# A change to a kernel

A Trainium2 kernel in raw Bass. Each change is traced through the code before it is run; then its result is given, and at the end why.

## The inputs

From the reference program:

~~~python
D_MODEL = 1024
BATCH = 1
SEQ = 256
DEPTH = 2
CHUNK = 64
DN_HEADS = 8
DN_DK = 128
DN_DV = 128
DN_WIDTH = DN_HEADS * DN_DK
CONV_K = 4
SA_HEADS = 8
SA_HD = 128
SA_WIDTH = SA_HEADS * SA_HD
IDX_HEADS = 8
IDX_HD = 64
TOPK_MAX = 256
Q_BLOCK = 128
XA_HEADS = 4
XA_HD = 256
XA_WIDTH = XA_HEADS * XA_HD
N_MEM = 256
ROPE_THETA = 500000.0
ROPE_DIV = 4
D_FF = ((8 * D_MODEL // 3 + 255) // 256) * 256
N_BRANCH = 3
NORM_EPS = 1e-6
IN_SIZES = (DN_WIDTH, DN_WIDTH, DN_HEADS * DN_DV, DN_HEADS * DN_DV, DN_HEADS, DN_HEADS,
            SA_WIDTH, SA_WIDTH, SA_WIDTH, IDX_HEADS * IDX_HD, IDX_HD, IDX_HEADS,
            XA_WIDTH, N_BRANCH * D_MODEL)
N_IN = sum(IN_SIZES)
GRID_W = 64
CTX_LEN = 256
N_EVEN = (DEPTH + 1) // 2
N_ODD = DEPTH // 2
N_MOD = 6
EPS = 1e-6
ROPE_BASE = 10000.0
POOL_WINDOWS = (2, 4, 8, 16)
POOL_GROUP = D_MODEL // 16
POOL_WIDTH = POOL_GROUP * len(POOL_WINDOWS)
DIFF_HEAD_DIM = 64
DIFF_V_DIM = 2 * DIFF_HEAD_DIM
MLA_HEADS = D_MODEL // 128
def setup_inputs(seed=0):
    out = dict(first_inputs(seed))
    for name, value in second_inputs(seed + 1).items():
        if name != "x":
            out[name + "_2"] = value
    return out
def setup_inputs(seed=0):
    import zlib
    import numpy as np
    out = dict(_drawn_inputs(seed))
    spreads = {}
    factors = {'norm_mem': 5.749,
     'dn_norm': 3.416,
     'mod_b_2': 2.856,
     'pool_scale_2': 2.674,
     'q_norm_g_2': 5.73,
     'kv_norm_g_2': 4.273}
    for name, (base, spread) in spreads.items():
        noise = np.random.default_rng([zlib.crc32(name.encode()), seed]).standard_normal(out[name].shape)
        drawn = base * np.exp(spread * noise) if base else spread * noise
        out[name] = __import__('jax').numpy.asarray(drawn.astype(out[name].dtype))
    for name, factor in factors.items():
        out[name] = (out[name] * factor).astype(out[name].dtype)
    return out
~~~

## The kernel

This version passes the check below. Parts that the changes do not touch are left out, as marked.

~~~python
import math
from contextlib import ExitStack
import numpy as np
import concourse.bass as bass
from concourse import mybir
F32 = mybir.dt.float32
I32 = mybir.dt.int32
F32R = mybir.dt.float32r
ACT = mybir.ActivationFunctionType
ALU = mybir.AluOpType
AXX = mybir.AxisListType.X
P = 128
# ... lines 13 to 20 left out
SAH = 8
# ... lines 22 to 26 left out
DH = 6
# ... lines 28 to 31 left out
RING = 6
# ... lines 33 to 52 left out
assert all(n >= min(T, 2 * T // (r + 1)) for r, n in enumerate(ROWS))
TILES = tuple((r, j, ROWS_AT[r] + P * j, min(P, ROWS[r] - P * j)) for r in range(NE) for j in range((ROWS[r] + P - 1) // P))
TILE_AT = tuple(next(n for n, x in enumerate(TILES) if x[0] == r) for r in range(NE))
# ... lines 56 to 58 left out
def rotation(pairs):
    r = np.zeros((P, P), np.float32)
    for out_row, in_row, sign in pairs:
        r[in_row, out_row] = sign
    return r
def make_consts():
# ... lines 65 to 67 left out
    c["ident"] = np.eye(P, dtype=np.float32)
# ... lines 69 to 114 left out
    at, off = {}, 0
    for name, a in parts.items():
        at[name] = (off, a.shape[1])
        off += a.shape[1]
    return np.ascontiguousarray(np.concatenate(list(parts.values()), axis=1)), at
def make_consts_2():
# ... lines 121 to 123 left out
    row, col = (t // 64).astype(np.float32), (t % 64).astype(np.float32)
    inv = (np.float32(10000.0) ** (-np.arange(16, dtype=np.float32) / 16)).astype(np.float32)
    ang = np.zeros((P, T), np.float32)
    for r in range(P):
        ang[r] = (row if r % 64 < 32 else col) * inv[r % 16]
# ... lines 129 to 148 left out
        self.banks = [ctx.enter_context(nc.psum_tensor(f"bank{b}", [P, 512], F32)) for b in range(BANKS)]
# ... lines 150 to 160 left out
    def at(self, stage, tag):
        return self.sem(stage), self.value(stage, tag)
# ... lines 163 to 171 left out
class Engine:
    def __init__(self, counts, eng, name):
        self.c, self.eng, self.name = counts, eng, name
        self.latest = None
    def count(self, stage=None, tag=None, by=1):
        stage = stage or f"{self.name}_step"
        n = self.c.advance(stage, by)
        if tag is not None:
# ... lines 180 to 189 left out
class Tensor(Engine):
    def __init__(self, counts, eng):
        super().__init__(counts, eng, "tensor")
        self.fills, self.turn, self.bank = [1] * BANKS, 0, None
        self.in_turn = BANKS
    def take(self, tag, bank=None):
        if bank is None:
            bank, self.turn = self.turn, (self.turn + 1) % self.in_turn
        held = self.fills[bank]
        self.fills[bank] += 1
        self.c.found[("bank", tag)] = (bank, self.fills[bank])
        self.bank = self.c.banks[bank]
        return self.c.sem(f"bank_read{bank}"), held
    def filled(self, tag):
        return self.count(f"bank_full{self.c.found[('bank', tag)][0]}", tag)
class Stream:
# ... lines 206 to 208 left out
    def add(self, name, source, n, width=SLAB, first=0, split=False):
        self.phases[name] = (source, self.total, n, width, first)
# ... lines 211 to 218 left out
    source, g0, _, _, _ = stream.phases["moe"]
    sync.wait_ge(*c.at("experts_ranked", "all"))
    for r in range(NE):
        at = sync.value_load(slab_of[0:1, r:r + 1], min_val=0, max_val=EXPERT_SLABS * (NE - 1))
# ... lines 223 to 229 left out
def load_stream(sync, stream, ring, c):
    for name, (source, g0, n, width, first) in stream.phases.items():
        if name == "moe":
            continue
        def load(i, slot, before):
            if before is not None:
                sync.wait_ge(c.sem(f"slab_done{slot}"), before)
            index = bass.ds(i, 1)
            sync.dma_start(ring[:, slot, 0:width], source[index].rearrange("a p n -> p (a n)"))\
# ... lines 239 to 252 left out
def gemm_tensor(te, stream, name, ring, tag, rhs, cols, tiles=KT):
    _, g0, n, _, _ = stream.phases[name]
# ... lines 255 to 280 left out
    _, g0, _, _, _ = stream.phases[name]
# ... lines 282 to 294 left out
    _, g0, n, _, _ = stream.phases[name]
# ... lines 296 to 311 left out
    ps = te.bank
    for i in range(tiles):
        last = te.c.nc.tensor.matmul(ps[:, 0:cols], k["ones"], squares[:, i, 0:cols],
                                     start=i == 0, stop=i == tiles - 1)
    last.then_inc(*te.filled(tag))
def norm_scalar(sc, tag, src, squares, root, tiles, cols):
    nc = sc.c.nc
    if sc.last_norm is not None:
# ... lines 320 to 323 left out
    ps = sc.c.bank(tag)
    nc.scalar.activation(root[:, 0:cols], ps[:, 0:cols], ACT.Sqrt, bias=sc.eps[:, 0:1], scale=1.0 / (tiles * P)).then_inc(*sc.emptied(tag))
    sc.last_norm = tag
def norm_vector(ve, tag, src, gain, root, out, tiles, cols, streams=None):
# ... lines 328 to 331 left out
    parts = [(slice(0, cols), gain, None)] if streams is None else streams
    for at, g, _ in parts:
# ... lines 334 to 336 left out
    if streams is not None:
        ins.then_inc(*ve.count())
        ve.eng.wait_ge(*ve.last())
        for at, _, shift in parts:
# ... lines 341 to 343 left out
def raw_high(sc, tag, src, gain, high, i, after):
    sc.eng.wait_ge(*after)
    sc.c.nc.scalar.activation(high[:, i, :], src[:, i, :], ACT.Copy, scale=gain[:, i:i + 1]).then_inc(*sc.count("raw_high", (tag, i)))
# ... lines 347 to 361 left out
        last = ve.c.nc.vector.tensor_tensor(low[:, i, :], hn[:, i, :], high[:, i, :], ALU.subtract)
# ... lines 363 to 366 left out
    ps = te.bank
    for i in range(tiles):
        last = te.c.nc.tensor.matmul(ps[:, 0:cols], k["ones"], squares[:, i, 0:cols], start=i == 0, stop=i == tiles - 1)
# ... lines 370 to 377 left out
def mean_scalar(sc, tag, root, tiles):
    sc.eng.wait_ge(*sc.c.full(tag))
    sc.c.nc.scalar.activation(root, sc.c.bank(tag)[:, 0:T], ACT.Sqrt, bias=sc.eps[:, 0:1], scale=1.0 / (tiles * P))\
# ... lines 381 to 385 left out
def square_pairs(sc, tag, src, squares, ready=None):
# ... lines 387 to 389 left out
        last = sc.c.nc.scalar.activation(squares[:, 2 * j:2 * j + 2, :], src[:, 2 * j:2 * j + 2, :], ACT.Square)
# ... lines 391 to 395 left out
def shifted_tiles(sc, tag, normed, shift, out, first=0, end=KT):
# ... lines 397 to 404 left out
def token_sums(te, k, tag, squares, heads, tiles, bank=None):
    te.eng.wait_ge(*te.take(("sums", tag), bank))
    ps = te.bank
    for p in range(tiles):
        for h in range(heads):
            n = 2 * (heads * p + h)
            last = te.c.nc.tensor.matmul(ps[:, n:n + 2], squares[:, h, p * P:(p + 1) * P], k["ones"][:, 0:2], start=True, stop=True)
    last.then_inc(*te.filled(("sums", tag)))
def token_spread(te, k, tag, values, heads, tiles, per_bank, js=None, bank=None):
    te.eng.wait_ge(*te.c.at("inverse", tag))
    for j in js or range(heads // per_bank):
        te.eng.wait_ge(*te.take(("spread", tag, j), bank))
        ps = te.bank
        for i in range(per_bank):
            for p in range(tiles):
                n = 2 * (heads * p + per_bank * j + i)
                last = te.c.nc.tensor.matmul(ps[:, (tiles * i + p) * P:(tiles * i + p + 1) * P], values[:, n:n + 1].to_broadcast([P, P]),
                                             k["ident"], start=True, stop=True)
        last.then_inc(*te.filled(("spread", tag, j)))
def token_root(sc, tag, values, n, scale):
    sc.eng.wait_ge(*sc.c.full(("sums", tag)))
    sc.c.nc.scalar.activation(values[:, 0:n], sc.c.bank(("sums", tag))[:, 0:n], ACT.Sqrt, bias=sc.eps[:, 0:1], scale=scale)\
        .then_inc(*sc.emptied(("sums", tag)))
# ... lines 428 to 446 stand in the diff
        tiles = x["turn"]
        te.eng.wait_ge(*te.take((tag, "turned", u)))
        ps = te.bank
        for j, (sub, kt) in enumerate(tiles):
            last = nc.tensor.transpose(ps[:, j * P:(j + 1) * P], P_of(u)[:, sub, kt * P:(kt + 1) * P], ident)
        last.then_inc(*te.filled((tag, "turned", u)))
    def out(u):
        x = units[u]
        te.eng.wait_ge(*te.c.empty((tag, "turned", u)))
        te.eng.wait_ge(*te.take((tag, "mixed", u)))
        ps = te.bank
        for col, pairs in x["out"](PT_of(u)):
            for j, (lhsT, rhs) in enumerate(pairs):
# ... lines 460 to 467 stand in the diff
            turned(u - 2)
        if 0 <= u - 3 < n:
            out(u - 3)
ATT_BUF = 3
def att_vector(ve, tag, units, P_of, mx, sm, scale, combine=None, kept=None, beside=None, after=0):
    nc = ve.c.nc
    n = len(units)
    def front(u):
        x = units[u]
        s, nk, subs = P_of(u), x["nk"], x["subs"]
        if x["mask"] is None:
            at = 0
            for b, bank in enumerate(x["logits"]):
                ve.eng.wait_ge(*ve.c.full((tag, "logits", u, b)))
                src = ve.c.bank((tag, "logits", u, b))[:, 0:512].rearrange("p (s k) -> p s k", s=len(bank))[:, :, 0:nk]
                ins = nc.vector.tensor_reduce(mx[:, u % ATT_BUF, at:at + len(bank)], src, AXX, ALU.max)
                at += len(bank)
            ins.then_inc(*ve.count())
            ve.eng.wait_ge(*ve.last())
            nc.vector.tensor_scalar(mx[:, u % ATT_BUF, 0:subs], mx[:, u % ATT_BUF, 0:subs], -scale, None,
# ... lines 488 to 491 left out
        at = 0
        for b, bank in enumerate(x["logits"]):
            ve.eng.wait_ge(*ve.c.full((tag, "logits", u, b)))
            ps = ve.c.bank((tag, "logits", u, b))
            m = len(bank)
            src = ps[:, 0:512].rearrange("p (s k) -> p s k", s=m)[:, :, 0:nk]
            ins = nc.vector.scalar_tensor_tensor(out=s[:, at:at + m, 0:nk], in0=src, scalar=scale,
                                                 in1=x["mask"].unsqueeze(1).to_broadcast([P, m, nk]),
                                                 op0=ALU.mult, op1=ALU.add)
            ins.then_inc(*ve.emptied((tag, "logits", u, b)))
            at += m
        ve.eng.wait_ge(*ve.last())
        nc.vector.tensor_reduce(mx[:, u % ATT_BUF, 0:subs], s[:, 0:subs, 0:nk], AXX, ALU.max).then_inc(*ve.count())
        ve.eng.wait_ge(*ve.last())
        nc.vector.tensor_scalar(mx[:, u % ATT_BUF, 0:subs], mx[:, u % ATT_BUF, 0:subs], -1.0, None,
                                        ALU.mult).then_inc(*ve.count("maxed", (tag, u)))
    def back(u):
        x = units[u]
        s, nk, subs = P_of(u), x["nk"], x["subs"]
        if x["mask"] is None:
            for b in range(len(x["logits"])):
                ve.eng.wait_ge(*ve.c.empty((tag, "logits", u, b)))
        else:
            ve.eng.wait_ge(*ve.c.at("exped", (tag, u)))
        if combine is not None:
            first, second = kept[:, u:u + 1], sm[:, u % ATT_BUF, 1:2]
            nc.vector.reciprocal(second, second).then_inc(*ve.count())
            ve.eng.wait_ge(*ve.last())
            nc.vector.scalar_tensor_tensor(out=second, in0=second, scalar=first, in1=combine, op0=ALU.mult, op1=ALU.mult).then_inc(*ve.count())
            ve.eng.wait_ge(*ve.last())
            nc.vector.scalar_tensor_tensor(out=s[:, 0, 0:nk], in0=s[:, 1, 0:nk], scalar=second, in1=s[:, 0, 0:nk],
                                           op0=ALU.mult, op1=ALU.add).then_inc(*ve.count("probs", (tag, u)))
            return
        r = sm[:, u % ATT_BUF, 0:subs]
        nc.vector.reciprocal(r, r).then_inc(*ve.count())
        ve.eng.wait_ge(*ve.last())
        for j in range(subs):
            ins = nc.vector.tensor_scalar(s[:, j, 0:nk], s[:, j, 0:nk], r[:, j:j + 1], None, ALU.mult)
        ins.then_inc(*ve.count("probs", (tag, u)))
    for u in range(n + 1 + after):
        if u < n:
            front(u)
        if 1 <= u <= n:
# ... lines 535 to 541 stand in the diff
        x = units[u]
        sc.eng.wait_ge(*sc.c.at("maxed", (tag, u)))
        if x["mask"] is None:
            if u >= ATT_BUF:
                sc.eng.wait_ge(*sc.c.full((tag, "turned", u - ATT_BUF)))
            at = 0
            for b, bank in enumerate(x["logits"]):
                ps = sc.c.bank((tag, "logits", u, b))[:, 0:512].rearrange("p (s k) -> p s k", s=len(bank))
                for i in range(len(bank)):
                    total = sm[:, u % ATT_BUF, at:at + 1] if kept is None or at else kept[:, u:u + 1]
                    ins = nc.scalar.activation(P_of(u)[:, at, 0:x["nk"]], ps[:, i, 0:x["nk"]], ACT.Exp, scale=scale,
                                               bias=mx[:, u % ATT_BUF, at:at + 1], accum_out=total)
                    at += 1
                ins.then_inc(*sc.emptied((tag, "logits", u, b)))
            return
        for j in range(x["subs"]):
            ins = nc.scalar.activation(P_of(u)[:, j, 0:x["nk"]], P_of(u)[:, j, 0:x["nk"]], ACT.Exp,
                                       bias=mx[:, u % ATT_BUF, j:j + 1], accum_out=sm[:, u % ATT_BUF, j:j + 1])
        ins.then_inc(*sc.count("exped", (tag, u)))
    def turned(u):
        x = units[u]
        sc.eng.wait_ge(*sc.c.full((tag, "turned", u)))
        ps = sc.c.bank((tag, "turned", u))
        if u >= ATT_BUF:
            sc.eng.wait_ge(*sc.c.full((tag, "mixed", u - ATT_BUF)))
        w = len(x["turn"]) * P
        nc.scalar.activation(PT_of(u)[:, 0:w], ps[:, 0:w], ACT.Copy).then_inc(*sc.emptied((tag, "turned", u)))
    def out(u):
        sc.eng.wait_ge(*sc.c.full((tag, "mixed", u)))
        ps = sc.c.bank((tag, "mixed", u))
# ... lines 572 to 579 stand in the diff
        if 0 <= u - 2 < n:
            turned(u - 2)
        if 0 <= u - 3 < n:
            out(u - 3)
def rounded_tensor(te, stream, name, rounded):
    _, g0, _, _, _ = stream.phases[name]
    s0 = stream.split[name]
    nc, c = te.c.nc, te.c
    high, low = rounded
    def products(q, turn, pairs, ready=None, summed=None, used=True):
        slot, g = (s0 + q) % 3, g0 + q
        te.eng.wait_ge(c.sem(f"slab_done{g % RING}"), turn + (g // RING + 1))
        for out, kk, xh, xl, start, stop in pairs:
            if ready:
                te.eng.wait_ge(*ready(kk))
            wh, wl = high[:, slot, kk * P:(kk + 1) * P], low[:, slot, kk * P:(kk + 1) * P]
            nc.tensor.matmul(out, wh, xh, start=start, stop=False, skip_group_check=True)
            nc.tensor.matmul(out, wl, xh, start=False, stop=False, skip_group_check=True)
# ... lines 598 to 603 left out
def round_high(sc, stream, name, ring, high, own=False):
    _, g0, _, width, _ = stream.phases[name]
    s0 = stream.split[name]
    nc, c = sc.c.nc, sc.c
    def step(q, turn):
# ... lines 609 to 612 left out
        nc.scalar.activation(high[:, s % 3, 0:width], ring[:, g % RING, 0:width], ACT.Copy).then_inc(c.sem("high_ready"), 1)
    return step
def round_low(eng, stream, name, ring, rounded, subtract):
    _, g0, _, width, _ = stream.phases[name]
# ... lines 617 to 619 left out
    def step(q, turn):
        g, s = g0 + q, s0 + q
        eng.eng.wait_ge(c.sem("high_ready"), turn * RING + (s + 1))
        subtract(low[:, s % 3, 0:width], ring[:, g % RING, 0:width], high[:, s % 3, 0:width], ALU.subtract)\
# ... lines 624 to 631 left out
def split_gemm_tensor(te, stream, name, tag, rounded, x, cols=T, part=None, ready=None, tiles=KT):
    _, g0, n, _, _ = stream.phases[name]
# ... lines 634 to 639 left out
    turns = loops(end) if first == 0 and ready is None else 0
# ... lines 641 to 656 left out
    _, g0, n, _, _ = stream.phases[name]
# ... lines 658 to 688 left out
def ffn_tensor(te, stream, name, tag, rounded, x, hidden, steps, raw=None, ready=None, normed=None, between=None, hook=None):
# ... lines 690 to 694 left out
    def gate_up(q, turn, bank, x=x):
# ... lines 696 to 742 left out
def ffn_scalar(sc, stream, name, tag, ring, high, silu, steps, raw=None, hook=None):
# ... lines 744 to 789 left out
    sc.latest = ("silu_ready", s0 + steps)
# ... lines 791 to 859 left out
def tiles_of(r):
    return [(n, j, at, rows) for n, (rank, j, at, rows) in enumerate(TILES) if rank == r]
# ... lines 862 to 871 left out
def experts_tensor(te, stream, rounded, picked, acted, hid, rows_out, spots, ident):
    _, g0, _, _, _ = stream.phases["moe"]
# ... lines 874 to 895 left out
    def turned(r, n, turn):
        te.eng.wait_ge(c.sem("moe_hidden"), turn * 2 + (MOE_CHUNKS * r + n + 1))
        for _, j, at, rows in tiles_of(r):
            ps = c.banks[4 + 2 * ((r + n) % 2) + j]
            for f in range(2):
                last = nc.tensor.transpose(ps[:, f * P:f * P + rows], acted[0:rows, (r + n) % 2, j, f * P:(f + 1) * P], ident[0:rows, 0:rows])
# ... lines 902 to 917 left out
    def scatter(r):
        te.eng.wait_ge(c.sem("moe_rows"), r + 1)
        pairs = [(part, n, j, rows) for n, j, at, rows in tiles_of(r) for part in range(2)]
        for i in range(KT):
            out = c.banks[i // 2][:, T * (i % 2):T * (i % 2 + 1)]
            for m, (part, n, j, rows) in enumerate(pairs):
                last = mm(out, rows_out[part][0:rows, j, i * P:(i + 1) * P], spots[0:rows, n, :], start=m == 0, stop=m == len(pairs) - 1)
# ... lines 925 to 938 left out
def experts_scalar(sc, stream, ring, high, acted, hid, rows_out, row_w):
    _, g0, _, _, _ = stream.phases["moe"]
# ... lines 941 to 950 left out
        for _, j, at, rows in tiles_of(r):
# ... lines 952 to 956 left out
        for _, j, at, rows in tiles_of(r):
# ... lines 958 to 960 left out
    def rows_high(r):
# ... lines 962 to 964 left out
        for n, j, at, rows in tiles_of(r):
            for half in range(2):
                last = nc.scalar.activation(rows_out[0][0:rows, j, 512 * half:512 * (half + 1)], c.banks[2 * j + half][0:rows, :],
                                            ACT.Copy, scale=row_w[0:rows, n:n + 1])
# ... lines 969 to 989 left out
    _, g0, _, _, _ = stream.phases["moe"]
# ... lines 991 to 1000 left out
        for _, j, at, rows in tiles_of(r):
# ... lines 1002 to 1006 left out
        for _, j, at, rows in tiles_of(r):
# ... lines 1008 to 1013 left out
        for n, j, at, rows in tiles_of(r):
# ... lines 1015 to 1052 left out
        last = nc.vector.memset(c.banks[b][:, 0:2], 0.0).then_inc(*ve.emptied(("moe", b)))
def tile_of(a, i):
    return a[:, bass.ds(i, 1), :].rearrange("p a t -> p (a t)")
def program(nc, dram, known):
    ctx = ExitStack()
    c = Counts(nc, ctx, known)
    with ctx:
# ... lines 1060 to 1081 left out
        arena = sb("arena", [P, 33 * T + 28 * T + 8 * 2048 + 1536])
        A = arena[:, 0:33 * T].rearrange("p (k t) -> p k t", t=T)
        Bq = arena[:, 33 * T:61 * T].rearrange("p (k t) -> p k t", t=T)
        W = arena[:, 61 * T:]
# ... lines 1086 to 1098 left out
        sm = lambda o, n: small[:, 256 + o:256 + o + n]
        beta, gneg, y0, y1, y2, gate = sm(0, 16), sm(16, 8), sm(24, 16), sm(40, 16), sm(56, 16), sm(72, 16)
        graw, gexp, bexp, iw = sm(88, 64), sm(152, 64), sm(216, 16), sm(232, 16)
        mx = sm(248, 6).rearrange("p (a b) -> p a b", b=2)
        smx = sm(254, 6).rearrange("p (a b) -> p a b", b=2)
        m8 = sm(264, 8)
        nrm = sm(272, 48)
        C = W[:, 0:24 * T].rearrange("p (k t) -> p k t", t=T)
# ... lines 1107 to 1132 left out
        even_w = (rounded("even_w_high", 23808, 3, SLAB), rounded("even_w_low", 26880, 3, SLAB))
        even_x = (rounded("even_x_high", 8192, KT, 2 * T), rounded("even_x_low", 4096, KT, 2 * T))
        merged_x = (rounded("merged_high", w_at + 14848, KT, T), rounded("merged_low", w_at + 12800, KT, T))
        branches = (A[:, 24:32, :], Bq[:, 16:24, :], C[:, 0:8, :])
        branch_tmp = W[:, 12288:12800].rearrange("p (a t) -> p a t", a=2)
        gates_w = (rounded("gates_w_high", w_at + 2048, 3, SLAB), rounded("gates_w_low", w_at + 5120, 3, SLAB))
        hidden = (rounded("hidden_high", 18432, 2, T), rounded("hidden_low", 18944, 2, T))
        ffn_x = [(rounded(f"ffn_x_high{s}", at, KT, T), rounded(f"ffn_x_low{s}", at + 2048, KT, T))
                 for s, at in enumerate((19456, 24576))]
        silu = arena[:, 23552:24064].rearrange("p (a t) -> p a t", a=2)
        exact = arena[:, 24064:24576].rearrange("p (a t) -> p a t", a=2)
        mtmp = W[:, 0:512].rearrange("p (a t) -> p a t", a=2)
        P_of = lambda u: att_p[:, u % 3]
        PT_of = lambda u: att_t[:, u % 3]
        T2 = 2 * T
        def room(at, tiles, cols):
            return arena[:, at:at + tiles * cols].rearrange("p (k t) -> p k t", t=cols)
        H, hn2, sq2 = room(0, KT, T2), room(4096, KT, T2), room(8192, KT, T2)
# ... lines 1151 to 1161 stand in the diff
        Zo, cqn, ckvn = room(12288, 7, T2), room(15872, 4, T), room(16896, 2, T2)
        QN, KV = room(17920, 12, T), room(20992, 16, T2)
        att_p3 = arena[:, 4096:7168].rearrange("p (r s k) -> p r s k", r=3, s=2)
        att_t3 = arena[:, 15872:17408].rearrange("p (r k) -> p r k", r=3)
        cq_x = (rounded("cq_high", 29184, 4, T), rounded("cq_low", 15872, 4, T))
        ckv_x = (rounded("ckv_high", 30208, 2, T2), rounded("ckv_low", 16896, 2, T2))
        out_w = (rounded("odd_out_w_high", 12288, 3, SLAB), rounded("odd_out_w_low", 29184, 3, SLAB))
        vtok3 = arena[:, 8192:12288].rearrange("p (a n) -> p a n", a=4)
        def placed(name, at, *shape):
            return nc.alloc_sbuf_tensor_at(name, [P, *shape], F32R, offset=at)
        late_x = (placed("late_x_high", squares_at, KT, T), placed("late_x_low", hn_at, KT, T))
        latent_x = (placed("latent_high", hn_at, KT, T), rounded("latent_low", 17920, KT, T))
        n_rows = ROWS_AT[NE]
        xtok = (placed("xtok_high", x_at, 2, D), placed("xtok_low", squares_at, 2, D))
        rows_out = (placed("rows_high", x_at, 2, D), placed("rows_low", squares_at, 2, D))
        hid = (placed("hid_high", hn_at, 2, 2, 2, P), placed("hid_low", hn_at + 4096, 2, 2, 2, P))
        picked = (rounded("picked_high", 4096, KT, n_rows), rounded("picked_low", 4096 + KT * n_rows, KT, n_rows))
        moe_at = 4096 + 2 * KT * n_rows
# ... lines 1180 to 1183 left out
        acted = arena[:, act_at:act_at + 1024].rearrange("p (a j n) -> p a j n", a=2, j=2)
        scr = arena[:, act_at:act_at + 1024]
# ... lines 1186 to 1190 left out
        kept = arena[:, act_at + 1024:act_at + 1024 + 256]
        five, ranked = kept[:, 0:40].rearrange("p (v e) -> p v e", v=5), kept[:, 40:80].rearrange("p (v r) -> p v r", v=5)
        chosen, key, rank_of = kept[:, 80:96], kept[:, 96:104], kept[:, 104:112]
        row_w = kept[:, 112:112 + len(TILES)]
        slab_of = kept[:, 128:136].bitcast(I32)
# ... lines 1196 to 1203 left out
        first_sums, head_eps = small[:, 240:264], small[:, 264:288]
        mx2 = small[:, 504:510].rearrange("p (a b) -> p a b", b=2)
        smx2 = small[:, 510:516].rearrange("p (a b) -> p a b", b=2)
        mod = lambda l, n, s: mods[:, l, 8 * n:8 * n + 8, s]
        both = lambda a, s: slice(0, T) if s == 0 else slice(T, T2)
        def diff_units():
            units = []
            for s in range(2):
                k0, nk = (0, T2) if s == 0 else (T, T)
                for p in range(NP2):
                    for h in range(DH):
                        q = slice(s * T + p * P, s * T + (p + 1) * P)
                        units.append(dict(
                            logits=[[(0, nk, [(Z[64 * j:64 * j + 64, 2 + h, q], Z[64 * j:64 * j + 64, 8 + h, k0:k0 + nk])])]
                                    for j in range(2)],
                            nk=nk, subs=2, mask=None, turn=[(0, kt) for kt in range(nk // P)],
                            out=lambda pt, h=h, nk=nk, k0=k0: [
                                (0, [(vtok2[:, k0 // P + kt, h * P:(h + 1) * P], pt[:, kt * P:(kt + 1) * P])
                                     for kt in range(nk // P)])],
                            dst=(Z[:, 2 + h, q], P)))
            return units
        def latent_units():
            units = []
            for p in range(NP2):
                for h in range(MH):
                    q, r = slice(p * P, (p + 1) * P), slice(64 * (h % 2), 64 * (h % 2) + 64)
                    units.append(dict(
                        logits=[[(0, T2, [(QN[:, h, q], KV[:, h, :]), (QN[r, 8 + h // 2, q], Zo[r, 6, :])])]],
                        nk=T2, subs=1, mask=None, turn=[(0, kt) for kt in range(4)],
# ... lines 1233 to 1235 left out
            return units
# ... lines 1237 to 1254 left out
        stream.add("uq", dram["w_uq"], 12, width=512, split=True)
        stream.add("ukv", dram["w_ukv"], 16, width=256, split=True)
# ... lines 1257 to 1260 left out
        def sa_units(l):
            units = []
            for p in range(NP2):
                for h in range(0, SAH, 2):
                    nk = P * (p + 1)
                    units.append(dict(
                        logits=[[((i * 256), nk, [(Bq[:, h + i, p * P:(p + 1) * P], Bq[:, SAH + h + i, 0:nk])])
# ... lines 1268 to 1274 left out
            return units
        def xa_units(l):
            units = []
            for p in range(NP2):
                for h in range(0, XAH, 2):
                    units.append(dict(
                        logits=[[(i * 256, T, [(C[:, 2 * (h + i) + d, p * P:(p + 1) * P], C[:, 8 + 2 * (h + i) + d, :])
# ... lines 1282 to 1288 left out
            return units
# ... lines 1290 to 1298 left out
        def _(pool):
# ... lines 1300 to 1308 left out
            for dst, name in ((H[:, :, T:T2], "ctx"), (rope[:, :, :].rearrange("p a t -> p (a t)"), "tables2"),
# ... lines 1310 to 1317 left out
        def _(pe):
            te = Tensor(c, pe)
            ident, mm = k["ident"], nc.tensor.matmul
# ... lines 1321 to 1323 left out
            def turn_mods(n):
                pe.wait_ge(*c.at("mods_row", n))
                for i in range(MOD_COLS // P):
                    at = 2 * (n * (MOD_COLS // P) + i)
                    if n % MOD_GROUPS < MODS_ALONE:
                        last = nc.tensor.transpose(mod_bank[:, at:at + 2], mrow[0:2, n % 2, i * P:(i + 1) * P], ident[0:2, 0:2])
# ... lines 1330 to 1332 left out
            def mixed_mod(l, name, q):
# ... lines 1334 to 1341 left out
                for j in range(4):
                    for a, rounded_w in enumerate(gates_w):
# ... lines 1344 to 1359 left out
            for l in range(DEPTH):
# ... lines 1361 to 1380 left out
                for p in range(NP2):
                    last = nc.tensor.transpose(ps[:, p * P:(p + 1) * P], A[:, 32, p * P:(p + 1) * P], ident)
# ... lines 1383 to 1395 left out
                for j, m in enumerate(("upto", "after", "chunk0", "chunk1")):
# ... lines 1397 to 1401 left out
                for g in range(4):
                    p, h0 = g // 2, 4 * (g % 2)
                    for name, at in (("ktok", 8), ("vtok", 16)):
                        pe.wait_ge(*te.take((name, l, g)))
                        ps = te.bank
                        for i in range(4):
                            last = nc.tensor.transpose(ps[:, i * P:(i + 1) * P], A[:, at + h0 + i, p * P:(p + 1) * P], ident)
# ... lines 1409 to 1425 left out
                for g in range(4):
# ... lines 1427 to 1430 left out
                    for i in range(4):
                        last = nc.tensor.transpose(ps[:, i * P:(i + 1) * P], Pl[:, 4 * g + i, :], ident)
                    last.then_inc(*te.filled(("x0", l, g)))
                for lev in range(1, 6):
                    for g in range(4):
# ... lines 1436 to 1445 left out
                        if lev > 1:
                            pe.wait_ge(*te.take(("turn", l, lev, g)))
                            ps = te.bank
                            for i in range(4):
                                last = nc.tensor.transpose(ps[:, i * P:(i + 1) * P], X[:, 4 * g + i, :], ident)
# ... lines 1451 to 1473 left out
                def rope_product(j):
# ... lines 1475 to 1484 left out
                    for i, m in enumerate(mats):
# ... lines 1486 to 1532 left out
                def sparse_values(j):
# ... lines 1534 to 1537 left out
                    for i in range(4):
                        last = nc.tensor.transpose(ps[:, i * P:(i + 1) * P], Bq[:, 16 + h0 + i, kt * P:(kt + 1) * P], ident)
# ... lines 1540 to 1556 left out
                att_tensor(te, k, ("sa", l), sa_units(l), P_of, PT_of, ident)
                pe.wait_ge(*c.at("late_split", (l, 3)))
                split_gemm_tensor(te, stream, f"xq{l}", l, mem_w, late_x)
                for j in range(4):
# ... lines 1561 to 1564 left out
                    for i in range(4):
                        last = nc.tensor.transpose(ps[:, i * P:(i + 1) * P], C[:, 16 + h0 + i, kt * P:(kt + 1) * P], ident)
# ... lines 1567 to 1569 left out
                att_tensor(te, k, ("xa", l), xa_units(l), P_of, PT_of, ident)
# ... lines 1571 to 1603 left out
                products(q, 0, [(bank[:, at], kk, even_x[0][:, kk, at], even_x[1][:, kk, at], kk == 0, kk == KT - 1)
                                for kk in range(KT)], ready, used=used)
            def x_sums(tag, src, bank, ready):
                pe.wait_ge(*te.take(tag, bank=bank))
                for i in range(KT):
                    if i % 2 == 0:
                        pe.wait_ge(*ready(i // 2))
                    last = mm(te.bank[:, 0:T], k["ones"], src[:, i, :], start=i == 0, stop=i == KT - 1)
                last.then_inc(*te.filled(tag))
            pe.wait_ge(*c.at("shift_split", (("e1", 1), KT - 1)))
            for q in range(3):
                pe.wait_ge(*te.take(("even_in", 0, q), bank=(g0 + q) % RING))
                even_slab(q, slice(T, T2), used=False)
                if q == 0:
                    x_sums("e1_plain", sq8, 6, lambda b: c.at("squared", ("e1_plain", b)) if b == 3 else c.at("x_squared", b))
                    x_sums("e1_gained", hn, 7, lambda b: c.at("squared", ("e1_gained", b)))
            for q in range(3):
                even_slab(q, slice(0, T), ready=(lambda kk: c.at("shift_split", (("e1", 0), kk))) if q == 0 else None)
# ... lines 1622 to 1627 stand in the diff
                    pe.wait_ge(*te.take(("axial", j), bank=6))
                    mm(te.bank[:, :].rearrange("p (a t) -> p a t", a=2), rot_ax, Z[:, 2 + 2 * j:4 + 2 * j, 0:T], start=True, stop=True).then_inc(*te.filled(("axial", j)))
                if q in (12, 14):
                    pe.wait_ge(*c.at("pooled", "all"))
                    for j in ((q - 12) // 2,):
                        pe.wait_ge(*te.take(("pool", j), bank=7))
                        mm(te.bank[:, :], pool_w[:, j * P:(j + 1) * P], Z[:, j, :], start=True, stop=True).then_inc(*te.filled(("pool", j)))
            for kt in range(4):
                for j in range(2):
                    pe.wait_ge(*c.empty(("even_in", 0, 19)))
                    pe.wait_ge(*te.take(("evt", kt, j)))
                    ps = te.bank
# ... lines 1640 to 1646 stand in the diff
            head_bank = te.bank
            def head_sum(u):
# ... lines 1649 to 1655 stand in the diff
            te.in_turn = BANKS
            token_spread(te, k, "heads", nrm, DH, 4, 1)
            def even_out(s, first, end):
                name = f"even_out{s}"
                products = rounded_tensor(te, stream, name, ffn_w)
                at = slice(s * T, (s + 1) * T)
                for q in range(first, end):
                    pe.wait_ge(*te.take((name, 0, q), bank=(stream.phases[name][1] + q) % RING))
                    products(q, 0, [(te.bank[:, 0:T], kk, pooled_high[:, kk, at] if kk < 2 else heads_high[:, kk - 2, at],
                                     mixed_low[:, kk, at], kk == 0, kk == KT - 1) for kk in range(KT)],
                             (lambda kk: c.at("mixed_split", max(kk, 1))) if s == q == 0 else None)
            even_out(0, 0, KT)
            even_out(1, 0, 1)
            folded_mean(te, k, ("e2", 0), root_mix, 6)
            even_out(1, 1, KT)
            for n, (side, sums) in enumerate(((("e2", 1), root_mem), (("o1", 0), root_mix))):
                pe.wait_ge(*c.at("shift_split", (("e2", n), KT - 1)))
                def hook(f):
# ... lines 1674 to 1688 left out
            split_gemm_tensor(te, stream, "ukv", 0, ffn_w, ckv_x, T2, ready=lambda kk: c.at("latent_split", ("ckv", 1)), tiles=2)
# ... lines 1690 to 1698 left out
            for kt in range(4):
                for j in range(2):
                    pe.wait_ge(*te.take(("ovt", kt, j)))
                    ps = te.bank
                    for i in range(4):
                        last = nc.tensor.transpose(ps[:, i * P:(i + 1) * P], KV[:, 8 + 4 * j + i, kt * P:(kt + 1) * P], ident)
# ... lines 1705 to 1707 left out
            att_tensor(te, k, "latent", latent_units(), lambda u: att_p3[:, u % 3], lambda u: att_t3[:, u % 3], ident)
# ... lines 1709 to 1725 left out
            for p in range(NP2):
                for j in range(2):
                    pe.wait_ge(*te.take(("xtok", p, j)))
                    ps = te.bank
                    for i in range(4):
                        last = nc.tensor.transpose(ps[:, i * P:(i + 1) * P], hn[:, 4 * j + i, p * P:(p + 1) * P], ident)
# ... lines 1732 to 1741 left out
            for n, (c0, c1) in enumerate(GATHERS):
# ... lines 1743 to 1756 left out
            for n, (r, j, at, rows) in enumerate(TILES):
# ... lines 1758 to 1760 left out
            for j in range(4):
                pe.wait_ge(*te.take(("spread", j)))
                ps = te.bank
                for i in range(2):
                    for p in range(NP2):
                        w = ranked[:, p, 2 * j + i:2 * j + i + 1].to_broadcast([P, P])
                        last = mm(ps[:, (2 * i + p) * P:(2 * i + p + 1) * P], w, ident, start=True, stop=True)
                last.then_inc(*te.filled(("spread", j)))
            experts_tensor(te, stream, moe_w, picked, acted, hid, rows_out, spots, ident)
            norm_tensor(te, k, "last", sq2, KT, T)
        @block.scalar
        def _(act):
# ... lines 1773 to 1792 left out
            for l in range(DEPTH):
# ... lines 1794 to 1806 left out
                def conv_first(i):
                    act.wait_ge(*c.empty((f"dn{l}", l, i)))
                    af(conv[0][:, i, :], A[:, i, :], ACT.Copy, scale=tap(i)).then_inc(*sc.count("conv_first", (l, i)))
# ... lines 1810 to 1816 left out
                for i in range(DN):
                    if i >= RAW:
# ... lines 1819 to 1821 left out
                        if i < 24:
                            af(conv[i // 8][:, i % 8, :], ps[:, 0:T], ACT.Copy, scale=tap(i)).then_inc(*sc.count("conv_first", (l, i)))
# ... lines 1824 to 1879 left out
                for g in range(4):
# ... lines 1881 to 1887 left out
                    af(DEC, DEC, ACT.Exp, scale=-1.0).then_inc(*sc.count())
# ... lines 1889 to 1957 left out
                att_scalar(sc, ("sa", l), sa_units(l), P_of, PT_of, mx, smx, beside=beside_sparse)
# ... lines 1959 to 1973 left out
                att_scalar(sc, ("xa", l), xa_units(l), P_of, PT_of, mx, smx, 1.0 / 16, beside_memory)
# ... lines 1975 to 2012 left out
                def ffn_hook(f):
                    if f == 2:
                        act.wait_ge(*c.at("second_loaded", "all"))
                        square_pairs(sc, ("e1", 1), H[:, :, T:T2], sq8)
                    if f == 4:
                        mean_scalar(sc, ("e1", 1), root_mem, KT)
                    if f == 6:
                        shifted_tiles(sc, ("e1", 1), hn, mod(0, 0, 1), even_x[0][:, :, T:T2])
# ... lines 2021 to 2028 left out
            for q in range(3):
                even_high(q, 0)
            act.wait_ge(*c.at("shift_split", (("e1", 1), KT - 1)))
            for b in range(4):
                act.wait_ge(*c.empty((DEPTH - 1, "ffn", b)))
                for i in range(2 * b, 2 * b + 2):
                    ins = af(hn[:, i, :], x[:, i, :], ACT.Square, scale=v["norm_final"][:, i:i + 1])
                ins.then_inc(*sc.count("squared", ("e1_gained", b)))
            af(sq8[:, 6:8, :], x[:, 6:8, :], ACT.Square).then_inc(*sc.count("squared", ("e1_plain", 3)))
            act.wait_ge(*c.full("e1_plain"))
            af(root_mix, c.bank("e1_plain")[:, 0:T], ACT.Copy, scale=EPS).then_inc(*sc.count("e1_small", "all"))
            mean_scalar(sc, "e1_plain", root_mem, KT)
            act.wait_ge(*c.empty("e1_gained"))
            af(root_mix, root_mix, ACT.Sqrt, bias=eps[:, 2:3], scale=1.0 / D).then_inc(*sc.count("e1_root", "all"))
            shifted_tiles(sc, ("e1", 0), hn, mod(0, 0, 0), even_x[0][:, :, 0:T])
            for i in range(20):
                act.wait_ge(c.sem("split_used"), stream.split["even_in"] + i + 1)
# ... lines 2046 to 2051 stand in the diff
                    ps = c.bank(("evt", kt, j))
                    af(vtok2[:, kt, 384 * j:384 * (j + 1)], ps[:, 0:384], ACT.Copy).then_inc(*sc.emptied(("evt", kt, j)))
            def head_square(u):
                act.wait_ge(*c.empty(("diff", "mixed", u)))
                at = slice(u // DH * P, (u // DH + 1) * P)
                af(head_sq[:, u % DH, at], Z[:, 2 + u % DH, at], ACT.Square).then_inc(*sc.count("head_squared", u))
            out_high = [round_high(sc, stream, f"even_out{s}", ring, ffn_w[0]) for s in range(2)]
            def beside_heads(u):
                if u >= 4:
                    head_square(u - 4)
                if u in (6, 7, 8):
# ... lines 2063 to 2070 stand in the diff
            shift = lambda l, n, s: mod(l, n, s)
            side = lambda s: H[:, :, s * T:(s + 1) * T]
            for h in range(DH):
                act.wait_ge(*c.at("head_normed", h))
                af(heads_high[:, h, :], Z[:, 2 + h, :], ACT.Copy).then_inc(*sc.count("mixed_high", 2 + h))
            for i in range(KT):
                out_high[(i + 3) // KT]((i + 3) % KT, 0)
                if i % 2:
                    act.wait_ge(*c.empty(("even_out0", 0, i)))
                    ins = af(sq8[:, i - 1:i + 1, :], side(0)[:, i - 1:i + 1, :], ACT.Square)
            ins.then_inc(*sc.count("squared", ("e2", 0)))
            out_high[1](3, 0)
            mean_scalar(sc, ("e2", 0), root_mix, KT)
            for q in range(4, 6):
                out_high[1](q, 0)
            shifted_tiles(sc, ("e2", 0), hn, shift(0, 3, 0), ffn_x[0][0], 0, 4)
            out_high[1](6, 0)
            shifted_tiles(sc, ("e2", 0), hn, shift(0, 3, 0), ffn_x[0][0], 4, KT)
# ... lines 2089 to 2133 left out
            square_pairs(sc, ("ckv", 1), Zo[:, 4:6, T:T2], sq8)
# ... lines 2135 to 2167 left out
            att_scalar(sc, "latent", latent_units(), lambda u: att_p3[:, u % 3], lambda u: att_t3[:, u % 3], mx2, smx2, 192 ** -0.5, latent_high)
# ... lines 2169 to 2187 left out
            for n, (c0, c1) in enumerate(GATHERS):
# ... lines 2189 to 2196 left out
        def _(dve):
# ... lines 2198 to 2246 left out
            for l in range(DEPTH):
# ... lines 2248 to 2279 left out
                for q in range(3, DN + SA):
# ... lines 2281 to 2309 left out
                    if l == 0 and q == DN + 20:
                        dve.wait_ge(*c.at("cond_silu", "all"))
                        copy(cond4[:, :, 0:2], cond[:, :, :]).then_inc(*ve.count())
                        tt(fold4[:, :], k["ident"][0:4, 0:2], k["ident"][0:4, 2:4], ALU.add).then_inc(*ve.count())
# ... lines 2314 to 2334 left out
                for g in range(4):
# ... lines 2336 to 2364 left out
                    tt(Pl[:, s4, :], k["ident"].unsqueeze(1).to_broadcast([P, 4, P]), mk, ALU.subtract).then_inc(*ve.count("inv0", (l, g)))
# ... lines 2366 to 2489 left out
                att_vector(ve, ("sa", l), sa_units(l), P_of, mx, smx, P ** -0.5)
                split_gemm_rest(ve, stream, f"xq{l}", ring, mem_w, tt)
                att_vector(ve, ("xa", l), xa_units(l), P_of, mx, smx, 1.0 / 16)
# ... lines 2493 to 2547 left out
                def ffn_hook(f):
                    if f == 2:
                        fold(ve, ("e1", 1), sq8, root_mem)
                    if f == 3:
# ... lines 2552 to 2558 left out
                        for n, (at_l, at, g) in enumerate(((0, 1, "norm1"), (0, 4, "norm2"), (1, 1, "norm1"), (1, 4, "norm2"))):
# ... lines 2560 to 2565 left out
                    if f == 5:
                        dve.wait_ge(*c.at("rooted", ("e1", 1)))
                        scaled_tiles(ve, ("e1", 1), H[:, :, T:T2], gains[:, 1, :], root_mem, hn)
                    if f == 7:
                        shifted_low(ve, ("e1", 1), hn, mod(0, 0, 1), even_x[0][:, :, T:T2], even_x[1][:, :, T:T2])
# ... lines 2571 to 2655 left out
            def axial_step(j):
# ... lines 2657 to 2663 left out
                tt(xx, xx, t, ALU.add).then_inc(*ve.count("axial_done", j))
# ... lines 2665 to 2693 left out
            def beside_heads(u):
# ... lines 2695 to 2698 left out
            att_vector(ve, "diff", diff_units(), lambda u: att_p2[:, u % 3], mx2, smx2, 64 ** -0.5, combine=lamb[:, 4:5], kept=first_sums,
                       beside=beside_heads)
            stt(out=head_eps, in0=first_sums, scalar=EPS, in1=first_sums, op0=ALU.mult, op1=ALU.mult).then_inc(*ve.count())
            dve.wait_ge(*c.full(("sums", "heads")))
            dve.wait_ge(*ve.last())
            stt(out=nrm[:, 0:8 * DH:2], in0=c.bank(("sums", "heads"))[:, 0:8 * DH:2], scalar=1.0 / P, in1=head_eps,
                op0=ALU.mult, op1=ALU.add).then_inc(*ve.emptied(("sums", "heads")))
            dve.wait_ge(*c.at("head_roots", "all"))
            nc.vector.reciprocal(nrm[:, 0:8 * DH:2], nrm[:, 0:8 * DH:2]).then_inc(*ve.count("inverse", "heads"))
            for h in range(DH):
# ... lines 2709 to 2715 left out
            mixed_rest(1 + DH, 2 + DH, heads_high[:, DH - 1:DH, :])
# ... lines 2717 to 2830 left out
            att_vector(ve, "latent", latent_units(), lambda u: att_p3[:, u % 3], mx2, smx2, 192 ** -0.5, beside=latent_low, after=4)
# ... lines 2832 to 2913 left out
            for n, (c0, c1) in enumerate(GATHERS):
# ... lines 2915 to 2921 left out
            for n, (r, j, at, rows) in enumerate(TILES):
# ... lines 2923 to 2934 left out
    kt, n = w.shape[0] // P, w.shape[1] // P
# ... lines 2936 to 2940 left out
def lay_out(i):
    sizes = (1024, 1024, 1024, 1024, 8, 8, 1024, 1024, 1024, 512, 64, 8, 1024, 3072)
    at = np.concatenate([[0], np.cumsum(sizes)])
# ... lines 2944 to 2990 left out
    for j, n in enumerate(("lambda_q1", "lambda_k1", "lambda_q2", "lambda_k2")):
# ... lines 2992 to 3040 left out
~~~

## The check

Each version is built for the chip and then run in the instruction-level simulator with its race detector on. The run must end, and the outputs must be finite and agree with the reference within bounds. A version can fail by a data race, a semaphore race, a deadlock, NaN or inf, wrong values, a read of memory that it has not written, or a refusal by the build. The simulator fills memory that was never written with NaN and refuses most reads of bytes that still belong to an earlier tile.

## Change 1, to the kernel above

~~~diff
--- before.py
+++ after.py
@@ -428,19 +428,20 @@
 def token_inverse(ve, tag, values, n):
     ve.eng.wait_ge(*ve.c.empty(("sums", tag)))
     ve.c.nc.vector.reciprocal(values[:, 0:n], values[:, 0:n]).then_inc(*ve.count("inverse", tag))
-def att_tensor(te, k, tag, units, P_of, PT_of, ident, beside=None):
+def att_logits(te, tag, units, u, banks=None):
+    nc = te.c.nc
+    x = units[u]
+    for b, bank in enumerate(x["logits"]):
+        te.eng.wait_ge(*te.take((tag, "logits", u, b), bank=banks[b] if banks else None))
+        ps = te.bank
+        for col, width, pairs in bank:
+            for j, (lhsT, rhs) in enumerate(pairs):
+                last = nc.tensor.matmul(ps[:, col:col + width], lhsT, rhs, start=j == 0,
+                                        stop=j == len(pairs) - 1)
+        last.then_inc(*te.filled((tag, "logits", u, b)))
+def att_tensor(te, k, tag, units, P_of, PT_of, ident, beside=None, begun=0):
     nc = te.c.nc
     n = len(units)
-    def logits(u):
-        x = units[u]
-        for b, bank in enumerate(x["logits"]):
-            te.eng.wait_ge(*te.take((tag, "logits", u, b)))
-            ps = te.bank
-            for col, width, pairs in bank:
-                for j, (lhsT, rhs) in enumerate(pairs):
-                    last = nc.tensor.matmul(ps[:, col:col + width], lhsT, rhs, start=j == 0,
-                                            stop=j == len(pairs) - 1)
-            last.then_inc(*te.filled((tag, "logits", u, b)))
     def turned(u):
         x = units[u]
         te.eng.wait_ge(*te.c.at("probs", (tag, u)))
@@ -460,8 +461,8 @@
                 last = nc.tensor.matmul(ps[:, col:col + P], lhsT, rhs, start=j == 0, stop=j == len(pairs) - 1)
         last.then_inc(*te.filled((tag, "mixed", u)))
     for u in range(n + 3):
-        if u < n:
-            logits(u)
+        if begun <= u < n:
+            att_logits(te, tag, units, u)
         if beside:
             beside(u)
         if 0 <= u - 2 < n:
@@ -535,7 +536,7 @@
             back(u - 1)
         if beside:
             beside(u)
-def att_scalar(sc, tag, units, P_of, PT_of, mx, sm, scale=None, beside=None, kept=None):
+def att_scalar(sc, tag, units, P_of, PT_of, mx, sm, scale=None, beside=None, kept=None, early=None):
     nc = sc.c.nc
     n = len(units)
     def exps(u):
@@ -572,8 +573,11 @@
         dst, cols = units[u]["dst"]
         src = ps[:, 0:cols] if dst.ndim == 2 else ps[:, 0:cols].rearrange("p (a b) -> p a b", b=P)
         nc.scalar.activation(dst, src, ACT.Copy).then_inc(*sc.emptied((tag, "mixed", u)))
+    if early is not None:
+        exps(early)
+        return
     for u in range(n + 3):
-        if u < n:
+        if u < n and (u or kept is None):
             exps(u)
         if beside:
             beside(u)
@@ -1151,11 +1155,11 @@
         Z = room(12288, 20, T2)
         mix_silu, mix_exact = H[:, 0:2, 0:T], H[:, 2:4, 0:T]
         axial_t = [squares[:, 512 * i:512 * (i + 1)].rearrange("p (a t) -> p a t", a=2) for i in range(2)]
-        att_p2 = arena[:, 22528:25600].rearrange("p (r s k) -> p r s k", r=3, s=2)
+        att_p2 = arena[:, 30208:33280].rearrange("p (r s k) -> p r s k", r=3, s=2)
         att_t2 = arena[:, 25600:27136].rearrange("p (r k) -> p r k", r=3)
         vtok2 = arena[:, 27136:30208].rearrange("p (a n) -> p a n", a=4)
         pools = [arena[:, 30208 + 1088 * i:30208 + 1088 * (i + 1)].rearrange("p (s e t) -> p s e t", s=2, e=2) for i in range(3)]
-        head_sq = room(30208, DH, T2)
+        head_sq = room(22528, DH, T2)
         pooled_high, heads_high = rounded("pooled_high", 10240, 2, T2), rounded("heads_high", 24576, DH, T2)
         mixed_low = rounded("mixed_low", 12288, KT, T2)
         odd_ctx = room(10240, KT, T)
@@ -1622,6 +1626,12 @@
             for q in range(3, 20):
                 pe.wait_ge(*te.take(("even_in", 0, q), bank=(g0 + q) % RING))
                 even_slab(q, slice(0, T2))
+                if q == 17:
+                    pe.wait_ge(*c.at("axial_done", 5))
+                    att_logits(te, "diff", diff_units(), 0, (6, 7))
+                if q == 19:
+                    for u in (1, 2):
+                        att_logits(te, "diff", diff_units(), u, [(g0 + 18 + 2 * u + b) % RING for b in range(2)])
                 if q >= 5 and q % 2 and q < 17:
                     j = (q - 5) // 2
                     pe.wait_ge(*c.empty(("even_in", 0, 2 + 2 * j + 1)))
@@ -1640,7 +1650,6 @@
                     for i in range(3):
                         last = nc.tensor.transpose(ps[:, i * P:(i + 1) * P], Z[:, 14 + 3 * j + i, kt * P:(kt + 1) * P], ident)
                     last.then_inc(*te.filled(("evt", kt, j)))
-            pe.wait_ge(*c.at("axial_done", 5))
             pe.wait_ge(*c.empty(("evt", 3, 1)))
             te.in_turn, te.turn = BANKS - 1, te.turn % (BANKS - 1)
             pe.wait_ge(*te.take(("sums", "heads"), bank=BANKS - 1))
@@ -1649,7 +1658,7 @@
                 pe.wait_ge(*c.at("head_squared", u))
                 return mm(head_bank[:, 2 * u:2 * u + 2], head_sq[:, u % DH, u // DH * P:(u // DH + 1) * P], k["ones"][:, 0:2], start=True, stop=True)
             att_tensor(te, k, "diff", diff_units(), lambda u: att_p2[:, u % 3], lambda u: att_t2[:, u % 3], ident,
-                       lambda u: u >= 5 and head_sum(u - 5))
+                       lambda u: u >= 5 and head_sum(u - 5), begun=3)
             for u in range(4 * DH - 2, 4 * DH):
                 last = head_sum(u)
             last.then_inc(*te.filled(("sums", "heads")))
@@ -2046,6 +2055,9 @@
                 af(Z[:, i, :], c.banks[(stream.phases["even_in"][1] + i) % RING][:, :], ACT.Copy).then_inc(*sc.emptied(("even_in", 0, i)))
                 if i + 3 < 20:
                     even_high(i + 3, 0)
+            diff_scalar = lambda **how: att_scalar(sc, "diff", diff_units(), lambda u: att_p2[:, u % 3], lambda u: att_t2[:, u % 3],
+                                                   mx2, smx2, 64 ** -0.5, kept=first_sums, **how)
+            diff_scalar(early=0)
             for kt in range(4):
                 for j in range(2):
                     act.wait_ge(*c.full(("evt", kt, j)))
@@ -2063,8 +2075,7 @@
                     out_high[0](u - 6, 0)
                 if u == 10:
                     af(pooled_high[:, :, :], Z[:, 0:2, :], ACT.Copy).then_inc(*sc.count("mixed_high", 1))
-            att_scalar(sc, "diff", diff_units(), lambda u: att_p2[:, u % 3], lambda u: att_t2[:, u % 3], mx2, smx2, 64 ** -0.5,
-                       beside_heads, kept=first_sums)
+            diff_scalar(beside=beside_heads)
             head_square(4 * DH - 1)
             act.wait_ge(*c.empty(("sums", "heads")))
             af(nrm[:, 0:8 * DH:2], nrm[:, 0:8 * DH:2], ACT.Sqrt).then_inc(*sc.count("head_roots", "all"))
~~~

### Trace

1. Hunks in order.
 - `att_logits` becomes a module function with optional `banks`. It touches `bank_full`/`bank_read` semaphores and logits tags.
 - `att_tensor` gains `begun`, and skips logits for `u < begun`.
 - `att_scalar` gains `early`, which runs `exps(early)` and returns. The main loop skips `exps(0)` when `kept` is given.
 - `att_p2` moves from 22528 to 30208..33280. `head_sq` moves from 30208 to 22528..25600.
 - On the tensor queue, diff logits 0 are issued at `q == 17` in banks 6 and 7. Logits 1 and 2 are issued at `q == 19` in ring banks.
 - The `axial_done` wait moves from after the `evt` transposes to `q == 17`. The "diff" attention call gets `begun=3`.
 - On the scalar queue, `diff_scalar(early=0)` comes before the `evt` copies. `diff_scalar(beside=beside_heads)` stays after them.

2. The other callers of `att_tensor` and `att_scalar`. With `begun=0` the test is `0 <= u < n`, as before. "sa", "xa" and "latent" pass no `kept`, so `u or kept is None` is true at u=0. For "diff", `kept=first_sums` skips u=0, and the early call does it once. Each `exps` is emitted exactly once.

3. Arena space. The size is 33*256 + 28*256 + 16384 + 1536 = 33536 words. `att_p2` ends at 33280, so it is inside.

4. Does the new `att_p2` collide with `pools` (30208..33472)? The first write is `exps(0)`, which waits for `maxed` of unit 0, and that follows logits 0 on the tensor queue. The tensor queue has by then passed `pe.wait_ge(*c.at("pooled", "all"))` at q=12 and 14. The pooling code itself is left out, but that named wait stands before the write.

5. Does the new `head_sq` (22528..25600) collide with `even_w_high`, which starts at 23808? `head_square(u)` waits `c.empty(("diff", "mixed", u))`. That mixing product comes after all even slabs in the tensor queue, and TensorE matmuls complete in program order. `heads_high` (24576..27648) overlaps it too, but its writer waits `head_normed`, downstream of the head sums that read `head_sq`. No clash appears there.

6. Data for the early logits. Unit 0 reads Z tiles 2 and 8, unit 1 reads 3 and 9, unit 2 reads 4 and 10. At q=17 the take of the even bank has waited for slabs up to 11, and the axial product j=5 waited for slab 13. `axial_done` 5 covers the rotated columns. The operands are ready.

7. Banks for unit 0. Bank 6 was last filled by axial j=5 at q=15, and bank 7 by pool j=1 at q=14. The takes wait for their readers. The code emptying pool is left out; the old take of bank 7 for `("sums", "heads")` preceded all logits, so that emptying did not depend on diff logits.

8. Banks for units 1 and 2: `(g0 + 18 + 2 * u + b) % RING`. With RING = 6, u=1 gives g0+20 and g0+21, which are the banks of slabs 14 and 15. u=2 gives g0+22 and g0+23, the banks of slabs 16 and 17. The scalar loop empties slabs 14..17 with nothing new in front, so these takes pass. After q=19, four of the six ring banks hold unread logits, and only the banks of slabs 18 and 19 are outside the set.

9. Who empties those four banks? For `mask` None, `front` in the vector code only reads them with `tensor_reduce`; it increments no `bank_read`. The increment is in `exps`: `ins.then_inc(*sc.emptied((tag, "logits", u, b)))`, on the scalar queue.

10. Next on the tensor queue are the `evt` transposes: kt 0..3, j 0..1, eight in all, each with `pe.wait_ge(*te.take(("evt", kt, j)))` and no bank. `take` then uses `bank, self.turn = self.turn, (self.turn + 1) % self.in_turn`. The constructor sets `self.in_turn = BANKS`. Bank 7 is used as a bank and PSUM has 8, so BANKS is 8. Eight takes in rotation visit all eight banks, whatever `turn` starts at.
 The reduction to `BANKS - 1` comes only after these takes. Lines before it are left out and could set `in_turn`, but 7 or 6 would still reach all or nearly all ring banks, so at least one logits bank of unit 1 or 2 is met.

11. Can the take pass on a bank with logits 1? `held = self.fills[bank]` counts the logits fill. The wait needs the matching `bank_read`, which means `exps(1)` or `exps(2)` must have run.

12. Scalar queue order after the even loop: `diff_scalar(early=0)` runs `exps(0)` and returns. Then comes `for kt ... act.wait_ge(*c.full(("evt", kt, j)))` for all eight copies. Only afterwards comes `diff_scalar(beside=beside_heads)`, whose u=1 iteration holds `exps(1)`.
 So the scalar queue waits for an `evt` fill that the tensor queue will not issue, because it waits for a bank that only the later `exps(1)` or `exps(2)` frees.

13. Could the vector engine or another queue break the cycle? Vector runs `front(0)`, `front(1)`, `back(0)`, `front(2)`, then `back(1)` waits `c.empty((tag, "logits", 1, b))`, also on scalar. It stalls as well. Previously all `evt` fills and copies preceded any diff logits, so the rotation only met banks already read.

14. Do banks 6 and 7 help? They are freed by `exps(0)`, and the slab 18 and 19 banks by the scalar loop. That makes four free banks for eight rotating takes. Each free bank is visited once, so the fifth take at the latest meets a held bank.

15. Weighing: the moved buffers and early operands are ordered by the printed lines. The circular wait between the `evt` takes on the tensor queue and the `evt` waits on the scalar queue arises on every schedule, since both queues are in program order. Forecast: the kernel stops at the `evt` transposes. The one reservation is a hidden `in_turn` setting of two or fewer.

Verdict before the run: it deadlocks (chance of passing: 5 in 100).

### Result

The version deadlocked.

~~~text
DeadlockException: Deadlock detected!
simulate(): machine quiescent with 24 timeline(s) still parked — deadlock:
  core 0 I-1128: parked on SemWait { wait: SyncWait { sync_type: semaphore, id: 110, ant_name: Some("slab_done2"), wait_mode: sem_ge_imm, wait_value: Some(89), wait_reg: None }, receive_overhead_ns: 0 }
  core 0 I-14546: parked on SemWait { wait: SyncWait { sync_type: semaphore, id: 120, ant_name: Some("bank_read5"), wait_mode: sem_ge_imm, wait_value: Some(111), wait_reg: None }, receive_overhead_ns: 29 }
  core 0 I-1933: parked on SemWait { wait: SyncWait { sync_type: semaphore, id: 123, ant_name: Some("result"), wait_mode: sem_ge_imm, wait_value: Some(1), wait_reg: None }, receive_overhead_ns: 8 }
  core 0 I-24101: parked on SemWait { wait: SyncWait { sync_type: semaphore, id: 145, ant_name: Some("bank_full5"), wait_mode: sem_ge_imm, wait_value: Some(51), wait_reg: None }, receive_overhead_ns: 8 }
[cut]
~~~

## Trying a fix

Steps 10 to 12 found it. I-14546 (`bank_read5`, 111) is likely the `evt` take, and I-24101 (`bank_full5`, 51) the scalar wait for that fill; the rest is cut. The `evt` takes need banks freed before their copies: 6 and 7, both emptied by `exps(0)`.

~~~diff
--- before.py
+++ after.py
@@ -1646,5 +1646,5 @@
                 for j in range(2):
                     pe.wait_ge(*c.empty(("even_in", 0, 19)))
-                    pe.wait_ge(*te.take(("evt", kt, j)))
+                    pe.wait_ge(*te.take(("evt", kt, j), bank=6 + j))
                     ps = te.bank
                     for i in range(3):
~~~

The first `evt` pair waits only for `exps(0)`, each later pair for the preceding scalar copies, so `exps(1)` and `exps(2)` are reached. Banks 6 and 7 are read again before the `heads` take and the seven-bank rotation. From `turned(0)` on, a take may wait for `exps(2)`, which needs nothing later from TensorE. The rotation's start changes, and left-out pooling and buffer code could hide a race behind the deadlock; neither seems probable. Chance of passing: 83 in 100.

The patched version passed the check.

The run confirms that pinning the `evt` groups to banks 6 and 7 ends the circular wait in the simulator; the patched version was not run on a chip. It cures the fault and keeps the early logits and moved buffers. It gives up rotation: eight groups share two banks, though those of slabs 18 and 19 are free too. Issuing `exps(1)` and `exps(2)` before the copies is another place, not tried. The remark above that the rotation's start changes does not hold with `in_turn` at BANKS, taken as 8: eight rotating takes bring `turn` back to where it stood, so pinning them leaves the start as it was. It could change only if a left-out line sets another `in_turn`.

## Why change 1 failed

The deciding rule comes from the code: each queue runs in program order, and a `take` waits for the reader of the bank's last fill, wherever that reader stands. Before the change all `evt` fills and copies preceded the diff logits, so no `evt` take met a bank whose reader stood behind those copies. A chip would hang too, as the Trainium skill's page on debugging hangs lists unsatisfiable semaphore waits as a cause (not run).

The trace in hindsight. Steps 10 to 12 decided it, and they hold. Step 10 took BANKS as 8 and left unseen `in_turn` settings open, since those lines are left out; the deadlock settles that no such setting saved the change. The clearances in steps 4 and 7 leaned on pool code that is left out, so step 15 went too far in calling the moved buffers ordered by the printed lines: what `pooled` covers is not printed. The patched version keeps the moved `att_p2`, `head_sq` and early logits, so those clearances hold in that simulator run.

To carry over. When work is issued early into banks that stay unread, list which queue frees each bank and where that release stands. Then check every later take that can reach one of those banks, by rotation or by name, against the waits in front of that release.
